# A change to a kernel

A Trainium2 kernel in raw Bass. Each change is traced through the code before it is run; then its result is given, and at the end why.

## The inputs

From the reference program:

~~~python
D_MODEL = 2048
BATCH = 1
SEQ = 128
DEPTH = 1
DEC_BATCH = 1
DEC_SEQ = 512
PAST_LEN = 128
GRID_W = 64
DN_HEADS = 8
DN_DK = 128
DN_DV = 128
DN_CONV = 5
ML_HEADS = 4
ML_DK = 128
ML_DV = 256
CHUNK = 64
N_EXPERTS = 16
EC_CAPACITY = 2
D_EXPERT = 1024
N_MOD = 6
EPS = 1e-6
DN_QK = DN_HEADS * DN_DK
DN_V = DN_HEADS * DN_DV
ML_QK = ML_HEADS * ML_DK
ML_V = ML_HEADS * ML_DV
DN_CONV_CH = 2 * DN_QK + DN_V
IN_SIZES = (DN_QK, DN_QK, DN_V, DN_V, 2 * DN_HEADS, 2 * DN_HEADS,
            ML_QK, ML_QK, ML_V, ML_V, 2 * ML_HEADS, 2 * ML_HEADS,
            D_MODEL, D_MODEL)
D_IN = sum(IN_SIZES)
kernel_name = 'hybrid_deltanet_mlstm_ec_diffusion_step'
_drawn_inputs = setup_inputs
def setup_inputs(seed: int = 0) -> dict:
    key = jax.random.key(seed)
    ks = iter(jax.random.split(key, 40))
    f32 = jnp.float32
    D = D_MODEL
    def nrm(shape, scale):
        return jax.random.normal(next(ks), shape, f32) * scale
    def gain(shape):
        return 1.0 + nrm(shape, 0.02)
    dt = jnp.exp(jax.random.uniform(next(ks), (DEPTH, 2, DN_HEADS), f32, -6.9, -2.3))
    a_init = jax.random.uniform(next(ks), (DEPTH, 2, DN_HEADS), f32, 1.0, 16.0)
    f_bias = jax.random.uniform(next(ks), (DEPTH, 2, ML_HEADS), f32, 3.0, 6.0)
    return {
        'x_prompt': nrm((BATCH, SEQ, D), 1.0),
        'x_sample': nrm((DEC_BATCH, DEC_SEQ, D), 1.0),
        'state_dn': nrm((DEC_BATCH, DEPTH, 2, DN_HEADS, DN_DK, DN_DV), 0.1),
        'state_ml_c': nrm((DEC_BATCH, DEPTH, 2, ML_HEADS, ML_DK, ML_DV), 0.1),
        'state_ml_n': nrm((DEC_BATCH, DEPTH, 2, ML_HEADS, ML_DK), 0.1),
        'state_ml_m': nrm((DEC_BATCH, DEPTH, 2, ML_HEADS), 0.5),
        'c': nrm((DEC_BATCH, D), 1.0),
        'c_ctx': nrm((D,), 1.0),
        'w_mod': nrm((DEPTH, D, N_MOD * D), 0.5 * D ** -0.5),
        'b_mod': nrm((DEPTH, N_MOD * D), 0.02),
        'pre1_gain': gain((DEPTH, D)),
        'w_in': nrm((DEPTH, D, D_IN), D ** -0.5),
        'b_in': nrm((DEPTH, D_IN), 0.02),
        'dn_conv_w': nrm((DEPTH, DN_CONV, DN_CONV_CH), DN_CONV ** -0.5),
        'dn_a_log': jnp.log(a_init),
        'dn_dt_bias': dt + jnp.log(-jnp.expm1(-dt)),
        'dn_onorm': gain((DEPTH, DN_DV)),
        'ml_i_bias': nrm((DEPTH, 2, ML_HEADS), 0.1),
        'ml_f_bias': f_bias,
        'ml_onorm': gain((DEPTH, ML_HEADS, ML_DV)),
        'w_up_a': nrm((DEPTH, DN_V, D), DN_V ** -0.5),
        'w_up_b': nrm((DEPTH, ML_V, D), ML_V ** -0.5),
        'w_out': nrm((DEPTH, D, D), D ** -0.5),
        'post1_gain': gain((DEPTH, D)),
        'pre2_gain': gain((DEPTH, D)),
        'w_router': nrm((DEPTH, D, N_EXPERTS), D ** -0.5),
        'w_gate': nrm((DEPTH, N_EXPERTS, D, D_EXPERT), D ** -0.5),
        'w_up': nrm((DEPTH, N_EXPERTS, D, D_EXPERT), D ** -0.5),
        'w_down': nrm((DEPTH, N_EXPERTS, D_EXPERT, D), D_EXPERT ** -0.5),
        'post2_gain': gain((DEPTH, D)),
    }
def setup_inputs(seed=0):
    import zlib
    import numpy as np
    out = dict(_drawn_inputs(seed))
    spreads = {}
    factors = {'state_ml_c': 2.963,
     'state_ml_n': 4.22,
     'state_ml_m': 2.889,
     'ml_onorm': 4.866,
     'post1_gain': 3.479,
     'post2_gain': 8.0}
    for name, (base, spread) in spreads.items():
        noise = np.random.default_rng([zlib.crc32(name.encode()), seed]).standard_normal(out[name].shape)
        drawn = base * np.exp(spread * noise) if base else spread * noise
        out[name] = jnp.asarray(drawn.astype(out[name].dtype))
    for name, factor in factors.items():
        out[name] = (out[name] * factor).astype(out[name].dtype)
    return out
~~~

## The kernel

This version passes the check below. Parts that the changes do not touch are left out, as marked.

~~~python
from contextlib import ExitStack
import numpy as np
import concourse.bass as bass
from concourse import mybir
ALU = mybir.AluOpType
ACT = mybir.ActivationFunctionType
F32 = mybir.dt.float32
F32R = mybir.dt.float32r
BF16 = mybir.dt.bfloat16
U32 = mybir.dt.uint32
AX = mybir.AxisListType
P = 128
D = 2048
KT = D // P
NP_TOK, NS_TOK = 128, 512
T = NP_TOK + NS_TOK
TT = T // P
GRID_W = 64
ROWS = NS_TOK // GRID_W
H_DN, H_ML, DV_ML = 8, 4, 256
N_EXP, F_EXP = 16, 1024
EXP_SLOTS, EXP_AHEAD = 8, 4
CAP_P, CAP_S = 2 * NP_TOK // N_EXP, 2 * NS_TOK // N_EXP
# ... lines 24 to 28 left out
QK_TILES, V_TILES, PERM_TILES, RASTER_TILES = 16, 8, 16, 48
# ... lines 30 to 52 left out
def wait(eng, sem, value):
    if not (isinstance(value, int) and value == 0):
        eng.wait_ge(sem, value)
class Bank:
    def __init__(self, tensor, filled, emptied, fills):
        self.t, self.filled, self.emptied = tensor, filled, emptied
        self.order = {f: n for n, f in enumerate(fills)}
# ... lines 60 to 68 left out
        self.sem = sem
# ... lines 70 to 86 left out
def col(ap3, t, a, b):
    n = ap3.shape[2]
    return ap3.rearrange("p t n -> p (t n)")[:, bass.ds(t * n + a, b - a)]
# ... lines 90 to 106 left out
HI_SLOTS = 3
# ... lines 108 to 119 left out
FRONT_PLACE = {load: place for place, load in enumerate(FRONT_LOADS)}
def part_number(p, j):
    return 7 * p + j
def phase_front(nc, k):
    def overlay(stack, specs):
        return [stack.enter_context(nc.sbuf_tensor(n, shape, dt)) for n, shape, dt in specs]
    QUARTER = [P, HALF_K, P]
    TOKENS = [P, HALF_K, HALF_T]
    with ExitStack() as mem:
        def sb(name, shape, dt=F32):
            return mem.enter_context(nc.sbuf_tensor(name, shape, dt))
# ... lines 131 to 143 left out
        PARTS = ("x0", "x1", "x2", "x3", "b21", "b12", "b11")
# ... lines 145 to 172 left out
        CV = T + 4
        S_RAW, S_CV = NP_TOK + 6, NP_TOK + 4
        CUT = CHUNKS[0][1] - NP_TOK
# ... lines 176 to 186 left out
        s = {n: k.sem(n) for n in ("chan_in", "const_in", "rowp_in", "cond_ready", "rows_zeroed", "x_rooted", "x_normed",
                                   "x_turned", "mod_used", "mod_copied", "mod_turned", "mod_stored", "a1_ready",
                                   "h_affine", "h_high", "h_low", "win_high", "win_low", "proj_summed", "evac", "conv",
# ... lines 190 to 192 left out
                                   "part_summed", "p1_copied", "out_made", "slot_in", "gated_out")}
        k.rows_out, k.last_stored = k.sem("rows_out"), k.sem("last_stored")
        vec_rows = rows[:, 0:P]
        landed = [k.sem(f"front_landed{b}") for b in range(FRONT_SLOTS)]
# ... lines 197 to 209 stand in the diff
        def columns_of(rows_ap, r0, r1):
            return rows_ap[:, NP_TOK:T].rearrange("p (c r) -> p r c", r=ROWS)[:, r0:r1, :]
        def grid(src):
            return src.rearrange("p (r c) -> p r c", c=GRID_W)
        with nc.Block() as block:
            @block.sync
            def _(sp):
                sp.dma_start(k.chan[:], k.d_chan).then_inc(s["chan_in"], 16)
                sp.dma_start(k.const[:], k.d_const).then_inc(s["const_in"], 16)
                for place, (kind, n) in enumerate(FRONT_LOADS):
                    slot = place % FRONT_SLOTS
                    if place >= FRONT_SLOTS:
                        old, m = FRONT_LOADS[place - FRONT_SLOTS]
                        sp.wait_ge(s["mod_used" if old == "mod" else "win_low"], m + 1)
# ... lines 224 to 236 left out
                sp.wait_ge(s["win_low"], N_CLASSIC - 2)
                load_part(0, T3, "b12_in")
                sp.wait_ge(s["win_low"], N_CLASSIC - 1)
                load_part(0, B11, "b11_in")
                sp.wait_ge(s["win_low"], N_CLASSIC)
# ... lines 242 to 260 left out
            def _(pool):
                pool.memset(rows[:], 0.0)
                pool.drain().then_inc(s["rows_zeroed"], 1)
                for kk in range(KT):
                    pool.wait_ge(s["h_affine"], kk + 1)
                    pool.tensor_copy(k.h_hi[:, :, kk, :], h32[kk % 2][:].rearrange("p (r t) -> p r t", r=2)
                                     ).then_inc(s["h_high"], 1)
                for n in range(N_TILES - 2):
                    p = (n - PAIR_TILE) // 2
                    if n < QK_TILES:
# ... lines 271 to 288 left out
            def _(pe):
# ... lines 290 to 309 left out
                        pe.wait_ge(s["mod_stored"], g)
                    for u in range(4):
                        mm = pe.transpose(mod_turn(g)[:, u * P:(u + 1) * P], rows[:, u * P:(u + 1) * P], k.ident)
                    mm.then_inc(s["mod_turned"], 1)
                def turn_x(kk):
# ... lines 315 to 321 stand in the diff
                    hi, lo = w_hi[1 - b], w_lo[1 - b]
                    for wt, hs in ((hi, (k.h_hi, k.h_lo)), (lo, (k.h_hi,))):
                        for h in hs:
                            for c in range(2):
                                mm = pe.matmul(bank[b][c][:, 0:HALF_T], wt[:, kk, :], h[:, c, kk, :],
                                               start=(kk == 0 and wt is hi and h is k.h_hi),
                                               stop=(kk == KT - 1 and wt is lo))
                    return mm
                def first_products(kk):
                    pe.wait_ge(s["h_low"], kk + 1)
# ... lines 332 to 342 stand in the diff
                    n = i * 4 + (base + u)
                    pe.wait_ge(s["sq"], n + 1)
                    pe.wait_ge(s["root"], n + 1)
                    pe.matmul(k.bank[4][:], k.ones, sq[:, NP_TOK:T], start=True, stop=True)
                    pe.matmul(k.bank[5][:, 0:P], k.ones, sq[:, 0:NP_TOK], start=True, stop=True
                              ).then_inc(s["ones"], 1)
                def part_products(p, j):
                    m = part_number(p, j)
                    pe.wait_ge(s["part_low"], m + 1)
                    hi, lo = part_hi[m % HI_SLOTS], part_lo(p, j)
                    left_hi, left_lo = left[j]
                    for kk in range(HALF_K):
                        for x, (w, a) in enumerate(((hi[:, kk, :], left_hi), (hi[:, kk, :], left_lo),
                                                    (lo[:, kk, :], left_hi))):
# ... lines 357 to 370 left out
                pe.wait_ge(s["win_low"], 1)
                for q in range(KT + 13, 2 * KT):
                    first_products(2 * (q - KT - 13))
                    first_products(2 * (q - KT - 13) + 1)
                    mod_chunk(q)
# ... lines 376 to 391 stand in the diff
                    project(0, 0, o)
                    if o == T_MLQ + 1:
                        pe.wait_ge(s["gates_read"], 1)
                        pe.wait_ge(s["mod_stored"], 2)
# ... lines 396 to 439 left out
            def _(act):
# ... lines 441 to 459 left out
                        cp = act.activation(rows[32 * j:32 * j + 2, :], mod_sum(g)[32 * j:32 * j + 2, :], ACT.Copy)
                    cp.then_inc(s["mod_copied"], 1)
                def affine(kk):
# ... lines 463 to 469 stand in the diff
                    op.then_inc(s["h_affine"], 1)
                def high(o):
                    place = FRONT_PLACE["win", o]
# ... lines 473 to 475 left out
                def to_raw(n):
# ... lines 477 to 479 left out
                    act.activation(raw[b][:, 2:2 + NP_TOK], bank[b][0][:, 0:P], ACT.Identity, bias=bias(n))
# ... lines 481 to 483 left out
                def silu(n, out):
                    act.wait_ge(s["conv"], n + 3)
                    act.activation(out[:, 0:NP_TOK], cv[:, 0:NP_TOK], ACT.Silu)
                    act.activation(out[:, NP_TOK:T], cv[:, S_CV:S_CV + NS_TOK], ACT.Silu).then_inc(s["silu"], 1)
                def roots(n):
# ... lines 489 to 491 left out
                    act.activation(rt[:, 0:NP_TOK], k.bank[5][:, 0:P], ACT.Sqrt, bias=bi, scale=sc)
                    act.activation(rt[:, NP_TOK:T], k.bank[4][:], ACT.Sqrt, bias=bi, scale=sc
# ... lines 494 to 509 left out
                for n in range(1, QK_TILES):
# ... lines 511 to 514 left out
                for n in range(QK_TILES, T_MLQ):
                    to_raw(n)
                    high(n + 2)
                    if n == QK_TILES:
# ... lines 519 to 521 left out
                def to_columns(out, banks, b, r0=0, r1=P):
                    out = out[r0:r1, NP_TOK:T].rearrange("p (c r) -> p r c", r=ROWS)
                    cut = CUT // GRID_W
                    for dst, src in ((out[:, 0:cut, :], banks[0][r0:r1, P:P + CUT]),
                                     (out[:, cut:ROWS, :], banks[1][r0:r1, 0:NS_TOK - CUT])):
                        ev = act.activation(dst, grid(src), ACT.Identity, bias=b)
# ... lines 528 to 530 left out
                act.activation(gm[:, 0:NP_TOK], gate_banks[0][0:48, 0:P], ACT.Identity, bias=bias(GATE_TILE)[0:48])
                act.activation(gm[0:32, NP_TOK:NP_TOK + CUT], gate_banks[0][0:32, P:P + CUT], ACT.Identity,
                               bias=bias(GATE_TILE)[0:32])
                act.activation(gm[0:32, NP_TOK + CUT:T], gate_banks[1][0:32, 0:NS_TOK - CUT], ACT.Identity,
# ... lines 535 to 538 left out
                def s_high(i, out, src):
                    act.wait_ge(s["s_sum"], i + 1)
                    act.activation(out, src, ACT.Copy).then_inc(s["s_high"], 1)
# ... lines 542 to 550 left out
                for o in range(T_MLQ + 1, N_CLASSIC):
# ... lines 552 to 554 left out
                    act.activation(ob[n % 2][:, 0:NP_TOK], bank[b][0][:, 0:P], ACT.Identity, bias=bias(n))
# ... lines 556 to 594 left out
            def _(dve):
# ... lines 596 to 604 left out
                def store_mod(g):
                    dve.wait_ge(s["mod_turned"], g + 1)
                    src = mod_turn(g)[:].rearrange("p (u j c) -> p u j c", u=4, j=4)
                    for part_ in (0, 1) if g < 2 else (g,):
                        j0, jn, m0 = (2 * part_, 2, part_ * KT + 8 * g) if g < 2 else (0, 4, part_ * KT)
                        add = dve.tensor_tensor(
                            k.modT[:, m0:m0 + 4 * jn, :].rearrange("p (j u) c -> p u j c", j=jn),
                            src[:, :, j0:j0 + jn, 0:2],
                            k.chan[:, V_BMOD + m0:V_BMOD + m0 + 4 * jn].rearrange("p (j u) -> p u j", j=jn).unsqueeze(3)
                            .to_broadcast([P, 4, jn, 2]), ALU.add)
                    add.then_inc(s["mod_stored"], 1)
                def first_gain(g):
                    dve.drain()
                    for c in range(2):
                        op = dve.scalar_tensor_tensor(
                            out=k.a1[:, 8 * g:8 * g + 8, c], in0=k.modT[:, KT + 8 * g:KT + 8 * g + 8, c], scalar=1.0,
                            in1=k.chan[:, V_PRE1 + 8 * g:V_PRE1 + 8 * g + 8], op0=ALU.add, op1=ALU.mult)
                    dve.drain().then_inc(s["a1_ready"], 1)
                def h_low(kk):
                    dve.wait_ge(s["h_high"], kk + 1)
                    dve.tensor_tensor(k.h_lo[:, :, kk, :], h32[kk % 2][:].rearrange("p (r t) -> p r t", r=2),
                                      k.h_hi[:, :, kk, :].bitcast(F32), ALU.subtract).then_inc(s["h_low"], 1)
                def low(o):
                    dve.wait_ge(s["win_high"], o + 1)
                    dve.tensor_tensor(w_lo[1 - o % 2][:].rearrange("p k n -> p (k n)"),
                                      ring[FRONT_PLACE["win", o] % FRONT_SLOTS][:],
                                      w_hi[1 - o % 2][:].rearrange("p k n -> p (k n)").bitcast(F32), ALU.subtract
                                      ).then_inc(s["win_low"], 1)
                def convolve(n):
                    dve.wait_ge(s["evac"], n + 3)
                    dve.wait_ge(s["silu"], n + 1)
                    for j in range(5):
                        tap = k.chan[:, V_CONV + 5 * n + j:V_CONV + 5 * n + j + 1]
                        src = raw[n % 2][:, j:j + CV]
                        if j == 0:
                            dve.tensor_scalar(cv[:], src, tap, None, ALU.mult)
                        else:
                            last = dve.scalar_tensor_tensor(out=cv[:], in0=src, scalar=tap, in1=cv[:],
                                                            op0=ALU.mult, op1=ALU.add)
# ... lines 644 to 659 left out
                for kk in range(KT // 2):
                    h_low(kk)
# ... lines 662 to 665 left out
                for kk in range(KT // 2, KT):
                    h_low(kk)
# ... lines 668 to 673 left out
                for n in range(1, QK_TILES):
# ... lines 675 to 678 left out
                for n in range(QK_TILES, T_MLQ):
                    convolve(n)
                    low(n + 2)
                    if n == QK_TILES:
# ... lines 683 to 688 left out
                def s_low(i, lo, hi, src):
                    dve.wait_ge(s["s_high"], i + 1)
                    dve.tensor_tensor(lo, src, full(hi), ALU.subtract).then_inc(s["s_low"], 1)
# ... lines 692 to 717 left out
                combine(s1, full(a_hi[1][0]), full(a_hi[1][1]), ALU.add)
                combine(s1, s1, full(a_lo[1][0]), ALU.add)
                combine(s1, s1, full(a_lo[1][1]), ALU.add).then_inc(s["s_sum"], 1)
# ... lines 721 to 726 left out
                combine(s3_sum[:], s3_sum[:], full(a_lo[0][0]), ALU.add)
# ... lines 728 to 743 left out
                def add_out(out, src, b, other):
                    return dve.scalar_tensor_tensor(out=out, in0=src, scalar=b, in1=other, op0=ALU.add, op1=ALU.add)
                for p in range(N_PAIRS):
# ... lines 747 to 754 left out
                    if p == 0:
                        combine(s4_sum, s4_sum, full(s2_lo[:]), ALU.subtract)
                        combine(s4_sum, s4_sum, full(a_lo[0][1]), ALU.add).then_inc(s["s_sum"], 1)
# ... lines 758 to 800 left out
                    dve.tensor_tensor(c21, shaped(bank_c[:, 0:HALF_T]), c21, ALU.add).then_inc(s["out_made"], 1)
# ... lines 802 to 828 left out
def phase_deltanet(nc, k):
    with ExitStack() as mem:
        def sb(name, shape):
            return mem.enter_context(nc.sbuf_tensor(name, shape, F32))
# ... lines 833 to 841 left out
        S = [[sb(f"S{'ps'[x]}{q}", [P, 4, P]) for q in range(4)] for x in range(2)]
# ... lines 843 to 871 left out
        with nc.Block() as block:
# ... lines 873 to 901 left out
            def _(pool):
# ... lines 903 to 907 left out
                def diagonals(step, tiles, _):
                    for q, d, h0 in QUADS:
                        if not isinstance(step, int):
                            A[q].wait_filled(pool, step + -1, "G")
                        c = d * 8 + h0
                        pool.tensor_tensor(dg[q][:], all_heads(k.ident), per_head(col(k.G[:], tiles[d], c, c + 4), P),
# ... lines 914 to 922 left out
            def _(pe):
                def fill(bank, step, name, args, width=P):
                    bank.wait_free(pe, step, name)
                    for h in range(4):
                        terms = args(h)
                        for n, (lhs, rhs) in enumerate(terms):
# ... lines 929 to 931 left out
                def turn(bank, step, name, src):
                    bank.wait_free(pe, step, name)
                    for h in range(4):
                        mm = pe.transpose(bank.t[:, h * P:(h + 1) * P], src(h), k.ident)
                    mm.then_inc(bank.filled, 1)
                def body(step, tiles, x):
# ... lines 938 to 957 left out
                    for n, s in enumerate(LEVELS[1:], 1):
# ... lines 959 to 988 left out
                for d, lhs in enumerate((k.tri[0], k.tri[1], k.ones)):
# ... lines 990 to 994 left out
            def _(act):
# ... lines 996 to 1007 left out
                def body(step, tiles, x):
# ... lines 1009 to 1013 left out
                    for q, d, h0 in QUADS:
                        A[q].wait_filled(act, step, "G")
                        for h in range(4):
                            c = d * 8 + h0 + h
                            ex = act.activation(DT[q][:, h, :], A[q].t[:, h * P:(h + 1) * P], ACT.Exp,
                                                bias=col(k.nG[:], tiles[d], c, c + 1))
                        ex.then_inc(A[q].emptied, 1)
                    for n, s in enumerate(LEVELS[1:], 1):
# ... lines 1022 to 1034 left out
                    for q, d, h0 in QUADS:
                        A[q].wait_filled(act, step, "P")
                        for h in range(4):
                            c = d * 8 + h0 + h
                            act.activation(vn[q][:, h, :], A[q].t[:, h * P:(h + 1) * P], ACT.Copy,
                                           scale=col(k.beta[:], tiles[d], c, c + 1))
                            ex = act.activation(vs[q][:, h, :], A[q].t[:, h * P:(h + 1) * P], ACT.Copy,
                                                scale=col(k.bw[:], tiles[d], c, c + 1))
# ... lines 1043 to 1045 left out
            def _(dve):
                dve.tensor_tensor(x24[:, :, 0:16], k.gates[:, :, 16:32], all_heads(k.rowp[:, R_DT:R_DT + 16], TT),
                                  ALU.add)
# ... lines 1049 to 1056 left out
                dve.tensor_tensor(k.ci[:], k.gates[:, :, 32:40], all_heads(k.rowp[:, R_IB:R_IB + 8], TT), ALU.add)
                dve.wait_ge(ba, 1)
                dve.scalar_tensor_tensor(out=gg[:], in0=x24[:], scalar=0.0, in1=l24[:], op0=ALU.max, op1=ALU.add)
# ... lines 1060 to 1086 left out
                def body(step, tiles, x):
# ... lines 1088 to 1093 left out
                    for q, d, h0 in QUADS:
                        A[q].wait_filled(dve, step, "KK")
                        A[q].wait_emptied(dve, step, "G")
                        for h in range(4):
                            c = d * 8 + h0 + h
                            op = dve.scalar_tensor_tensor(
                                out=NT[q // 2][:, 1 - d, h, :], in0=A[q].t[:, h * P:(h + 1) * P],
                                scalar=col(k.beta[:], tiles[d], c, c + 1), in1=DT[q][:, h, :],
# ... lines 1102 to 1106 left out
                    for n, s in enumerate(LEVELS):
# ... lines 1108 to 1123 left out
                    for q, d, h0 in QUADS:
# ... lines 1125 to 1127 left out
                        for h in range(4):
                            c = d * 8 + h0 + h
                            o = col(k.o_dn[:], tiles[d], (h0 + h) * P, (h0 + h + 1) * P)
                            op = dve.scalar_tensor_tensor(out=o, in0=B[q].t[:, h * P:(h + 1) * P],
                                                          scalar=col(k.eG[:], tiles[d], c, c + 1), in1=o,
                                                          op0=ALU.mult, op1=ALU.add)
# ... lines 1134 to 1137 left out
                        for h in range(4):
                            c = d * 8 + h0 + h
                            op = dve.scalar_tensor_tensor(out=R[q][:, h, :], in0=A[q].t[:, h * P:(h + 1) * P],
                                                          scalar=col(k.neg_eG[:], tiles[d], c, c + 1),
                                                          in1=vtok[q][:, h, :], op0=ALU.mult, op1=ALU.add)
                        op.then_inc(A[q].emptied, 1)
                    dve.drain()
                    for q, d, h0 in QUADS:
# ... lines 1146 to 1148 left out
                        o = col(k.o_dn[:], tiles[d], h0 * P, (h0 + 4) * P)
                        dve.tensor_tensor(o, o, A[q].t[:], ALU.add).then_inc(A[q].emptied, 1)
                        B[q].wait_filled(dve, step, "S")
                        for h in range(4):
                            c = d * 8 + h0 + h
                            op = dve.scalar_tensor_tensor(out=S[x][q][:, h, :], in0=S[x][q][:, h, :],
                                                          scalar=col(k.eT[:], tiles[d], c, c + 1),
                                                          in1=B[q].t[:, h * P:(h + 1) * P], op0=ALU.mult, op1=ALU.add)
# ... lines 1157 to 1163 left out
def phase_mlstm(nc, k):
    DA = DV_ML + 1
    with ExitStack() as mem:
        def sb(name, shape):
            return mem.enter_context(nc.sbuf_tensor(name, shape, F32))
# ... lines 1169 to 1173 left out
        nu = dirs("numerator", [P, 4, DA])
        S = [dirs(f"C{'ps'[x]}", [P, 4, DA]) for x in range(2)]
        m = [dirs(f"m{'ps'[x]}", [P, 4]) for x in range(2)]
        M, nM, mx, nMl, inter, enm, carry, wS, rden, bM = (
            dirs(n, [P, 4]) for n in ("M", "negM", "maxC", "negMend", "inter", "exp_neg_m", "carry", "wend",
                                      "rden", "bM"))
        bank = [{f: Bank(k.bank[4 * d + n], k.sem(f"ml{f}_filled{d}"), k.sem(f"ml{f}_emptied{d}"), M_FILLS[f])
                 for n, f in enumerate("ABCD")} for d in range(2)]
        landed2 = [[k.sem(f"ml_landed{b}_{d}") for d in range(2)] for b in range(2)]
# ... lines 1183 to 1188 stand in the diff
        def steps(eng, body):
            body(0, (0, 0), 0, 0, 1)
            with eng.Fori(0, (TT - 1) // 2) as i:
                body(i * 2 + 1, (i * 2 + 1, i * -2 + (TT - 1)), 1, 1, i + 1)
                body(i * 2 + 2, (i * 2 + 2, i * -2 + (TT - 2)), 1, 0, i + 2)
        def gate(t3, tiles, d, h=None):
            a, b = (4 * d, 4 * d + 4) if h is None else (4 * d + h, 4 * d + h + 1)
            return col(t3[:], tiles[d], a, b)
        with nc.Block() as block:
            @block.sync
            def _(sp):
# ... lines 1200 to 1205 left out
                for d in range(2):
                    sp.dma_start(S[1][d][:, :, 0:DV_ML], k.d_smc[d].rearrange("h p n -> p h n")).then_inc(state_in, 16)
                    for h in range(4):
                        sp.dma_start(S[1][d][:, h, DV_ML:DA], k.d_smn[d, h:h + 1, :].rearrange("a p -> p a")
# ... lines 1210 to 1220 left out
                for d in range(2):
                    sp.dma_start(k.o_smc[d].rearrange("h p n -> p h n"), S[0][d][:, :, 0:DV_ML]).then_inc(state_out, 16)
                    for h in range(4):
                        sp.dma_start(k.o_smn[d, h:h + 1, :].rearrange("a p -> p a"), S[0][d][:, h, DV_ML:DA]
# ... lines 1225 to 1228 left out
            def _(pool):
# ... lines 1230 to 1234 left out
                pool.memset(k.o_ml[:], 0.0)
                pool.drain().then_inc(o_zeroed, 1)
                def body(step, tiles, x, buf, loads):
                    for d in range(2):
                        if not isinstance(step, int):
# ... lines 1240 to 1244 left out
            def _(pe):
                pe.wait_ge(s[0]["ready"], 1)
                def body(step, tiles, x, buf, loads):
                    staged = staged2[buf]
                    for d in range(2):
# ... lines 1250 to 1255 left out
                        for n, f in enumerate("BC"):
# ... lines 1257 to 1302 left out
            def _(act):
                act.wait_ge(s[0]["ready"], 1)
                def body(step, tiles, x, buf, loads):
                    for d in range(2):
                        b = bank[d]
                        b["A"].wait_filled(act, step, "kT")
                        if not isinstance(step, int):
                            act.wait_ge(s[d]["kw"], step)
                        act.activation(ktok[d][:], h4(b["A"].t[:]), ACT.Copy).then_inc(b["A"].emptied, 1)
                        for n, f in enumerate("BC"):
                            b[f].wait_filled(act, step, ("v01", "v23")[n])
                            act.activation(vtok[d][:, 2 * n:2 * n + 2, 0:DV_ML],
                                           b[f].t[:].rearrange("p (h n) -> p h n", h=2), ACT.Copy
                                           ).then_inc(b[f].emptied, 1)
                    for d in range(2):
                        b = bank[d]
                        b["D"].wait_filled(act, step, "Mbc")
                        if not isinstance(step, int):
# ... lines 1321 to 1328 left out
                        for t4 in (inter, enm, carry, wS):
                            act.activation(t4[d][:], t4[d][:], ACT.Exp)
                        act.drain().then_inc(s[d]["scalars"], 1)
                    for h in range(4):
# ... lines 1333 to 1338 stand in the diff
                        act.activation(square[:, h, :], col(k.o_dn[:], tiles[0], h * P, (h + 1) * P), ACT.Square,
                                       accum_out=col(k.dn_ms[:], tiles[0], h, h + 1))
                steps(act, body)
                act.drain()
                act.activation(k.dn_rs[:], k.dn_ms[:], ACT.Sqrt, bias=k.eps, scale=1.0 / P).then_inc(dn_rooted, 1)
            @block.vector
            def _(dve):
                dve.wait_ge(s[0]["ready"], 1)
                for d in range(2):
# ... lines 1348 to 1362 stand in the diff
                        b["D"].wait_filled(dve, step, "Cbc")
                        dve.tensor_reduce(mx[d][:], h4(b["D"].t[:]), AX.X, ALU.max).then_inc(b["D"].emptied, 1)
                        dve.drain()
                        dve.tensor_tensor(M[d][:], mx[d][:], m[x][d][:], ALU.max)
                        dve.drain()
                        dve.tensor_scalar(nM[d][:], M[d][:], -1.0, None, ALU.mult)
                        dve.tensor_tensor(inter[d][:], m[x][d][:], M[d][:], ALU.subtract)
                        dve.tensor_tensor(bM[d][:], M[d][:], gate(k.b_ml, tiles, d), ALU.add)
                        dve.drain()
                        dve.tensor_scalar(enm[d][:], bM[d][:], -1.0, None, ALU.mult)
# ... lines 1373 to 1379 stand in the diff
                        dve.tensor_tensor(carry[d][:], m[x][d][:], nMl[d][:], ALU.add)
                        dve.tensor_tensor(wS[d][:], gate(k.ci, tiles, d), nMl[d][:], ALU.add)
                        dve.drain().then_inc(s[d]["expo"], 1)
                        dve.tensor_tensor(m[x][d][:], gate(k.b_tot, tiles, d), nMl[d][:], ALU.subtract)
# ... lines 1384 to 1389 stand in the diff
                        dve.tensor_scalar(wS[d][:], wS[d][:], K_SCALE, None, ALU.mult)
                        dve.drain()
                        dve.tensor_tensor(kw[d][:], ktok[d][:], per_head(wS[d][:], P), ALU.mult
                                          ).then_inc(s[d]["kw"], 1)
                    for h in range(4):
                        for d in range(2):
# ... lines 1396 to 1399 left out
                            dve.tensor_tensor(nu[d][:, h, :], nu[d][:, h, :], b[fp].t[:, 0:DA], ALU.add
                                              ).then_inc(b[fp].emptied, 1)
                    for h in range(4):
                        for d in range(2):
                            f = bank[d]["BC"[h % 2]]
                            f.wait_filled(dve, step, f"S{h}")
                            dve.scalar_tensor_tensor(out=S[x][d][:, h, :], in0=S[x][d][:, h, :],
                                                     scalar=carry[d][:, h:h + 1], in1=f.t[:, 0:DA],
                                                     op0=ALU.mult, op1=ALU.add).then_inc(f.emptied, 1)
# ... lines 1409 to 1411 left out
                    for d in range(2):
                        dve.tensor_tensor(rden[d][:].unsqueeze(2), nu[d][:, :, DV_ML:DA], nu[d][:, :, DV_ML:DA], ALU.mult)
                        dve.tensor_scalar(mx[d][:].unsqueeze(2), nu[d][:, :, DV_ML:DA], -1.0, None, ALU.mult)
                    dve.drain()
                    for d in range(2):
                        dve.tensor_tensor(rden[d][:].unsqueeze(2), nu[d][:, :, DV_ML:DA], mx[d][:].unsqueeze(2), ALU.max)
                    dve.drain()
                    for d in range(2):
                        dve.tensor_tensor(rden[d][:], rden[d][:], enm[d][:], ALU.max)
                    dve.drain()
                    for d in range(2):
                        dve.reciprocal(rden[d][:], rden[d][:])
# ... lines 1424 to 1430 stand in the diff
    with ExitStack() as mem:
        def sb(name, shape):
            return mem.enter_context(nc.sbuf_tensor(name, shape, F32))
        square = k.ybT.rearrange("p k t -> p (k t)").rearrange("p (t h n) -> p t h n", t=TT, h=H_ML)
# ... lines 1435 to 1443 left out
        with nc.Block() as block:
# ... lines 1445 to 1457 left out
            def _(act):
                for t in range(TT):
                    for h in range(H_ML):
                        act.activation(square[:, t, h, :], k.o_ml[:, t, h * DV_ML:(h + 1) * DV_ML], ACT.Square,
                                       accum_out=ml_ms[:, t, h:h + 1])
                act.drain()
                act.activation(ml_rs[:], ml_ms[:], ACT.Sqrt, bias=k.eps, scale=1.0 / DV_ML).then_inc(ml_rooted, 1)
# ... lines 1465 to 1468 left out
                for t in range(TT):
                    for h in range(H_ML):
                        v = k.o_ml[:, t, h * DV_ML:(h + 1) * DV_ML]
# ... lines 1472 to 1474 left out
            def _(dve):
# ... lines 1476 to 1478 left out
                def gate(b, t):
                    y, g = ((k.yaT, k.z_gate), (k.ybT, k.mo_gate))[b]
                    for half in range(2):
                        dve.wait_ge(turned, 2 * TT * b + 2 * t + half + 1)
                        src, cs = h4(bank(b, t, half)[:]), slice(4 * half, 4 * half + 4)
                        if b == 1 and t > 0:
                            w0, wn = (t - 1) * (P // ROWS), P // ROWS
                            for j in range(4):
                                def raster(a):
                                    return a[:, 4 * half + j, NP_TOK:T].rearrange("p (r c) -> p c r", r=ROWS)[
                                        :, w0:w0 + wn, :]
                                op = dve.tensor_tensor(raster(y), src[:, j, :].rearrange("p (c r) -> p c r", r=ROWS),
                                                       raster(g), ALU.mult)
                        else:
                            tokens = slice(t * P, (t + 1) * P)
                            op = dve.tensor_tensor(y[:, cs, tokens], src, g[:, cs, tokens], ALU.mult)
# ... lines 1495 to 1507 left out
            def _(pe):
                for b, (o, scaled) in enumerate(((k.o_dn, dn_scaled), (k.o_ml, ml_scaled))):
# ... lines 1510 to 1521 left out
PARTS = ((0, 3 * P), (3 * P, T))
# ... lines 1523 to 1527 left out
def phase_merge(nc, k):
    def overlay(stack, specs):
        return [stack.enter_context(nc.sbuf_tensor(n, shape, dt)) for n, shape, dt in specs]
    with ExitStack() as mem:
# ... lines 1532 to 1582 left out
        with nc.Block() as block:
# ... lines 1584 to 1595 left out
            def _(pool):
                pool.memset(zero[:], 0.0)
                pool.drain()
                for n in range(FIRST_TILES):
                    if n >= 2:
                        pool.wait_ge(s["read"], n - 1)
                    for j, t0 in enumerate((T_GA, T_GB)):
# ... lines 1603 to 1627 left out
            def _(pe):
                def merge_tile(n):
# ... lines 1630 to 1634 left out
                    for kk in range(KT):
# ... lines 1636 to 1638 left out
                        for wt, ys in ((wh, (y_hi, y_lo)), (wl, (y_hi,))):
                            for yy in ys:
                                for c, (lo, hi) in enumerate(PARTS):
                                    mm = pe.matmul(banks[c][:, 0:hi - lo], wt[:, kk, :], yy[c][:, kk, :],
# ... lines 1643 to 1647 left out
                def out_tile(n):
# ... lines 1649 to 1652 left out
                    for i, t in enumerate(GROUPS[part]):
# ... lines 1654 to 1657 left out
                        for j in range(4):
# ... lines 1659 to 1661 left out
                            hi, lo = y_hi[part][:, kk, i * P:(i + 1) * P], y_lo[part][:, kk, i * P:(i + 1) * P]
                            pe.matmul(out, hi, wh[:, j, :], start=(kk == 0), stop=False)
                            pe.matmul(out, hi, wl[:, j, :], start=False, stop=False)
                            mm = pe.matmul(out, lo, wh[:, j, :], start=False, stop=(kk == KT - 1))
# ... lines 1666 to 1722 left out
            def _(act):
# ... lines 1724 to 1728 left out
                def split(kk, part):
                    lo, hi = PARTS[part]
# ... lines 1731 to 1823 left out
            def _(dve):
# ... lines 1825 to 1828 left out
                def split(kk, part):
                    lo, hi = PARTS[part]
                    return dve.tensor_tensor(y_lo[part][:, kk, :], y[:, kk, lo:hi], y_hi[part][:, kk, :].bitcast(F32),
                                             ALU.subtract)
                def merge(n):
# ... lines 1834 to 1842 left out
                    dve.tensor_tensor(y[:, n, :], gated[0][:], gated[1][:], ALU.add).then_inc(s["merged"], 1)
                    dve.drain()
                def means(group):
                    a, b = GROUPS[group][0], GROUPS[group][-1] + 1
                    dve.wait_ge(s["evicted"], 12 if group == 0 else N_FILLS)
                    dve.tensor_reduce(mean[:, a:b], ssq[:, a:b, :], AX.X, ALU.add).then_inc(s["meaned"], 1)
# ... lines 1849 to 1859 left out
                def add_x(t):
                    dve.wait_ge(x_in[t % 2], 16 * (t // 2 + 1))
                    dve.tensor_tensor(xb[t % 2][:], xb[t % 2][:], y2[:, t, :], ALU.add).then_inc(s["x1_done"], 1)
# ... lines 1863 to 1970 left out
def load_expert_tile(k, sp, n):
    e, j = divmod(n, EXP_TILES)
    if j < GU_TILES:
        half, which, part = j // 8, j // 4 % 2, j % 4
        src = (k.d_wgate, k.d_wup_e)[which][e * 8 + 4 * half + part]
    else:
        c, half = DOWN_ORDER[j - GU_TILES]
        src = k.d_wdown[e * 8 + 2 * c + half]
    sp.dma_start(k.expert_ring[:, n % EXP_SLOTS], src.rearrange("p k n -> p (k n)")
                 ).then_inc(k.expert_landed[n % EXP_SLOTS], 16)
def phase_experts(nc, k):
    NSLOT, NSPLIT = EXP_SLOTS, EXP_AHEAD
    FT = F_EXP // P
    HALF = 512
    ALL = N_EXP * EXP_TILES
    with ExitStack() as mem:
        def sb(name, shape, dt=F32):
            return mem.enter_context(nc.sbuf_tensor(name, shape, dt))
        w, landed = k.expert_ring, k.expert_landed
        with ExitStack() as early:
            places = [early.enter_context(nc.sbuf_tensor(n, [P, 4, HALF], F32R)) for n in (
# ... lines 1992 to 2018 left out
        with nc.Block() as block:
# ... lines 2020 to 2039 left out
            def _(pool):
# ... lines 2041 to 2046 left out
                for e in range(N_EXP):
# ... lines 2048 to 2053 left out
                    pool.indirect_dma_start(k.d_y[:, :], bass.IndirectOffsetOnAxis(ap=k.idx[:, e:e + 1], axis=0),
                                            ye[e % 2][:], None, compute_op=ALU.add).then_inc(s["scattered"], 16)
                pool.wait_ge(s["scattered"], 16 * N_EXP)
            @block.tensor
            def _(pe):
# ... lines 2059 to 2076 left out
                def three(out, a_hi, a_lo, n, q, first, last):
                    hi, lo = w_hi[n][:, q, :], w_lo[n][:, q, :]
# ... lines 2079 to 2179 left out
            def _(dve):
# ... lines 2181 to 2226 left out
                def finish(t, parts):
# ... lines 2228 to 2230 left out
                    for cs in parts:
                        dve.scalar_tensor_tensor(out=x1[:, t, cs], in0=gained(t)[:, cs], scalar=rstd[:, t:t + 1],
                                                 in1=x1[:, t, cs], op0=ALU.mult, op1=ALU.add).then_inc(added, 1)
# ... lines 2234 to 2240 left out
def build(nc, ins, outs):
    with ExitStack() as ctx:
# ... lines 2243 to 2250 left out
        def sb(stack, name, shape, dt=F32):
            return stack.enter_context(nc.sbuf_tensor(name, shape, dt))
# ... lines 2253 to 2255 left out
        k.bank = [ctx.enter_context(nc.psum_tensor(f"bank{b}", [P, 512], F32)) for b in range(8)]
# ... lines 2257 to 2287 left out
            k.o_ml = sb(front, "o_ml", [P, TT, 1024])
# ... lines 2289 to 2321 left out
    kk, n = w.shape
# ... lines 2323 to 2328 left out
    e, kk, n = w.shape
# ... lines 2330 to 2382 left out
~~~

## The check

Each version is built for the chip and then run in the instruction-level simulator with its race detector on. The run must end, and the outputs must be finite and agree with the reference within bounds. A version can fail by a data race, a semaphore race, a deadlock, NaN or inf, wrong values, a read of memory that it has not written, or a refusal by the build. The simulator fills memory that was never written with NaN and refuses most reads of bytes that still belong to an earlier tile.

## Change 1, to the kernel above

~~~diff
--- before.py
+++ after.py
@@ -197,13 +197,13 @@
         x_landed = [k.sem(f"x_landed{t}") for t in range(TT)]
         stored = k.proj_stored = [k.sem(f"proj_stored{b}") for b in range(2)]
         bank = [[k.bank[2 * b], k.bank[2 * b + 1]] for b in range(2)]
-        x_sample, x_prompt = k.bank[4:6], k.bank[6:8]
+        x_sample, x_prompt = k.bank[4:6], [k.bank[6][:, P * b:P * (b + 1)] for b in range(2)]
         bank_a, bank_c, bank_d, bank_b = k.bank[2], k.bank[3], k.bank[0], k.bank[1]
         part_bank = {B11: bank_a, T3: bank_c, T1: bank_d, T2: bank_b, B21: bank_a, T4: bank_c, B22: bank_d}
         def mod_sum(g):
-            return k.bank[3 * g] if g < 2 else k.bank[7 - 2 * (g % 2)]
+            return k.bank[7 * g] if g < 2 else k.bank[7 - 2 * (g % 2)]
         def mod_turn(g):
-            return k.bank[2] if g < 2 else k.bank[6]
+            return k.bank[2 + 5 * g] if g < 2 else k.bank[6]
         def wait_landed(eng, place):
             eng.wait_ge(landed[place % FRONT_SLOTS], 16 * (place // FRONT_SLOTS + 1))
         GROUP_END = {(KT * (g + 1) - EARLY_MODS - 1) // len(MOD_AFTER): g for g in range(2, MOD_GROUPS)}
@@ -315,7 +315,7 @@
                     if kk >= 2:
                         pe.wait_ge(s["h_affine"], kk - 1)
                     for t in range(TT):
-                        out = x_prompt[kk % 2][:, 0:P] if t == 0 else x_sample[kk % 2][:, (t - 1) * P:t * P]
+                        out = x_prompt[kk % 2] if t == 0 else x_sample[kk % 2][:, (t - 1) * P:t * P]
                         mm = pe.transpose(out, x_tok[:, t, kk * P:(kk + 1) * P], k.ident)
                     mm.then_inc(s["x_turned"], 1)
                 def products(b, kk):
@@ -332,11 +332,14 @@
                     mm = products(0, kk)
                     if kk == KT - 1:
                         mm.then_inc(s["proj_summed"], 1)
-                def project(i, per, base):
+                def second_products(kk):
+                    pe.wait_ge(s["h_low"], kk + 1)
+                    products(1, kk)
+                def project(i, per, base, kk0=0):
                     o = i * per + base
                     pe.wait_ge(s["win_low"], o + 1)
                     pe.wait_ge(s["evac"], o + 1)
-                    for kk in range(KT):
+                    for kk in range(kk0, KT):
                         mm = products(base % 2, kk)
                     mm.then_inc(s["proj_summed"], 1)
                 def sum_squares(i, base, u):
@@ -376,16 +379,21 @@
                 first_products(6)
                 first_products(7)
                 turn_mod(1)
+                pe.wait_ge(s["win_low"], 2)
                 for kk in range(KT // 2, KT):
                     turn_x(kk)
                     if kk >= KT // 2 + 2:
                         first_products(kk - 2)
+                    second_products(kk - KT // 2)
                 for kk in range(KT - 2, KT):
                     first_products(kk)
-                with pe.Fori(0, QK_TILES // 4) as i:
+                for u in range(4):
+                    project(0, 4, 1 + u, KT // 2 if u == 0 else 0)
+                    sum_squares(0, 0, u)
+                with pe.Fori(0, QK_TILES // 4 - 1) as i:
                     for u in range(4):
-                        project(i, 4, 1 + u)
-                        sum_squares(i, 0, u)
+                        project(i + 1, 4, 1 + u)
+                        sum_squares(i + 1, 0, u)
                 for o in range(QK_TILES + 1, N_CLASSIC):
                     if 17 <= o < 25:
                         mod_chunk(2 * KT + o - 17)
@@ -463,7 +471,7 @@
                     act.wait_ge(s["x_turned"], kk + 1)
                     if kk >= 2:
                         act.wait_ge(s["h_low"], kk - 1)
-                    for c, (src, lo, hi) in enumerate(((x_prompt[kk % 2][:, 0:P], 0, NP_TOK),
+                    for c, (src, lo, hi) in enumerate(((x_prompt[kk % 2], 0, NP_TOK),
                                                        (x_sample[kk % 2][:], NP_TOK, T))):
                         op = act.activation(h32[kk % 2][:, lo:hi], src, ACT.Identity,
                                             bias=k.modT[:, kk, c:c + 1], scale=k.a1[:, kk, c:c + 1])
@@ -1183,6 +1191,7 @@
         sems = ("ready", "dgC", "dgM", "max", "expo", "scalars", "kw", "nu", "den")
         s = [{n: k.sem(f"ml_{n}{d}") for n in sems} for d in range(2)]
         state_in, state_out, prompt_done = k.sem("ml_state_in"), k.sem("ml_state_out"), k.sem("ml_prompt_done")
+        o_added = [k.sem(f"ml_o_added{d}") for d in range(2)]
         o_zeroed, gates_in, dn_rooted = k.sem("ml_o_zeroed"), k.sem("bo_gates_in"), k.sem("dn_rooted")
         square = sb("dn_square", [P, H_DN, P])
         END = (P - 1, 0)
@@ -1333,6 +1342,8 @@
                         for d in range(2):
                             fq = "BC"[h % 2]
                             bank[d][fq].wait_filled(act, step, f"NQ{h}")
+                            if h == 0 and not isinstance(step, int):
+                                act.wait_ge(o_added[d], step)
                             act.activation(nu[d][:, h, :], bank[d][fq].t[:, 0:DA], ACT.Copy,
                                            scale=inter[d][:, h:h + 1]).then_inc(bank[d][fq].emptied, 1)
                     for h in range(H_DN):
@@ -1348,15 +1359,14 @@
                     dve.tensor_copy(m[1][d][:], k.rowp[:, R_M0 + 4 * d:R_M0 + 4 * d + 4])
                 dve.drain()
                 places = [(step, (TT - step) % TT) for step in range(TT)]
-                def outputs(step):
+                def outputs(step, d):
                     if step == 0:
                         dve.wait_ge(o_zeroed, 1)
-                    for d in range(2):
-                        for h in range(4):
-                            o = col(k.o_ml[:], places[step][d], h * DV_ML, (h + 1) * DV_ML)
-                            dve.scalar_tensor_tensor(out=o, in0=nu[d][:, h, 0:DV_ML], scalar=rden[d][:, h:h + 1],
-                                                     in1=o, op0=ALU.mult, op1=ALU.add)
-                        dve.drain()
+                    for h in range(4):
+                        o = col(k.o_ml[:], places[step][d], h * DV_ML, (h + 1) * DV_ML)
+                        dve.scalar_tensor_tensor(out=o, in0=nu[d][:, h, 0:DV_ML], scalar=rden[d][:, h:h + 1],
+                                                 in1=o, op0=ALU.mult, op1=ALU.add)
+                    dve.drain().then_inc(o_added[d], 1)
                 def body(step, tiles, x):
                     for d in range(2):
                         b = bank[d]
@@ -1373,7 +1383,7 @@
                         dve.tensor_tensor(dgM[d][:], all_heads(k.ident), per_head(nM[d][:], P), ALU.mult
                                           ).then_inc(s[d]["dgM"], 1)
                     if step > 0:
-                        outputs(step - 1)
+                        outputs(step - 1, 0)
                     for d in range(2):
                         b = bank[d]
                         b["D"].wait_emptied(dve, step, "Mbc")
@@ -1384,6 +1394,8 @@
                         b["A"].wait_filled(dve, step, "QK")
                         dve.scalar_tensor_tensor(out=PT[d][:], in0=h4(b["A"].t[:]), scalar=K_SCALE, in1=ET[d][:],
                                                  op0=ALU.mult, op1=ALU.mult).then_inc(b["A"].emptied, 1)
+                    if step > 0:
+                        outputs(step - 1, 1)
                     for d in range(2):
                         dve.wait_ge(s[d]["scalars"], step + 1)
                         bank[d]["A"].wait_emptied(dve, step, "kT")
@@ -1424,7 +1436,8 @@
                     dve.drain()
                 for step in range(TT):
                     body(step, places[step], min(step, 1))
-                outputs(TT - 1)
+                for d in range(2):
+                    outputs(TT - 1, d)
                 dve.wait_ge(dn_rooted, 1)
                 dve.reciprocal(k.dn_rs[:], k.dn_rs[:])
 def phase_branch_outputs(nc, k):
~~~

### Trace

1. Hunks in order.
- `x_prompt` goes from banks 6 and 7 to two 128-column views of bank 6. `mod_sum(1)` moves from bank 3 to 7, and `mod_turn(1)` from bank 2 to 7.
- `turn_x` (PE) writes `x_prompt[kk % 2]` directly.
- `second_products(kk)` is new and accumulates tile 1 into banks 2 and 3. `project` gains `kk0`.
- PE waits `win_low` 2 before the second x loop, runs eight `second_products` there, peels four tiles, and shortens the Fori to 3 trips with `i + 1`.
- `affine` (ACT) reads the new views.
- mLSTM gets semaphores `o_added[0..1]`. ACT waits on them before rewriting `nu`. DVE splits `outputs` by direction and moves d=1 after the `PT` products. The tail loops over d.

2. Tile 1 coverage. `second_products(kk - KT // 2)` for kk = 8..15 gives k indices 0..7. `project(0, 4, 1, 8)` gives 8..15. `start=(kk == 0 and wt is hi and h is k.h_hi)` fires at index 0 and `stop` at index 15. Tile 0's group is open meanwhile in banks 0 and 1, and tile 1's in banks 2 and 3, so neither start flag clears the other's bits. `proj_summed` is still raised once per tile.

3. Weights for tile 1. `products(1, kk)` reads `w_hi[0]` and `w_lo[0]`. `low(1)` writes `w_lo[1 - 1 % 2]`, index 0, and raises `win_low` to 2. The new wait covers it. Tile 2 uses the other index, and tile 3 overwrites index 0 only in a later turn.

4. Could `wait_ge(s["win_low"], 2)` deadlock? PE then has yet to issue `turn_x(8)`, and DVE's `h_low(8)` depends on that through `h_affine` and `h_high`. `low(1)` must therefore stand before the loop `for kk in range(KT // 2, KT)` on DVE, and `high(1)` before affine 8 on ACT. Those calls lie in left-out lines 644 to 659 or 662 to 665, and 494 to 509. The printed loops call `low(n + 2)` from tile n, so tiles 0 and 1 are prefetched before them, but the exact place is not printed. No finding.

5. Banks 2 and 3 before the first `second_products`. `mod_turn(0)` is bank 2, read by DVE `store_mod(0)`. That precedes `first_gain(0)`, whose drain raises `a1_ready`. The affine step reads `k.a1`, then `h_high`, then `h_low`, and `second_products(0)` waits `h_low` 1. Bank 3 no longer holds `mod_sum(1)`. Ordered.

6. Bank 7. `mod_sum(1)` accumulates chunks there while `turn_x` runs, which is why prompt view 1 left it. `turn_mod(1)` transposes from `rows`, which ACT filled by copying `mod_sum(1)`, so the overwrite must follow `mod_copied`; that wait is in left-out lines. `store_mod(1)` reads bank 7 and then feeds a1 for kk >= 8. The next writer is `mod_sum(2)`, also bank 7, from o = 17, after all the h_low values. Ordered through the same chain.

7. Loop indices. Peeled u = 0..3 gives tiles 1..4. Fori trips 0, 1, 2 give `i + 1` = 1..3 and tiles 5..16. `sum_squares` gives n = 0..3, then 4..15. These equal the former sequence. `base % 2` still matches tile parity.

8. Bank 6. PE's `turn_x(kk)` writes columns 0:128 for even kk and 128:256 for odd kk. ACT's `affine(kk)` reads the same columns. Is PE's write for kk ordered against ACT's read for kk - 1 in the other half? The guard is `pe.wait_ge(s["h_affine"], kk - 1)`. For kk = 2 it needs value 1, so only affine(0) is complete. Affine(1) may then be reading columns 128:256 of bank 6 while the transpose for kk = 2 writes columns 0:128. Formerly kk = 1 used bank 7 and kk = 2 bank 6.

9. Does another wait close it in the second loop? Between `turn_x(9)` and `turn_x(10)` PE runs `second_products(1)`, which needs `h_low` 2. `turn_x(10)` needs `h_affine` 9, meaning affine(8) is done. Affine(9) is covered by neither. At kk = 15, `turn_x(15)` needs `h_affine` 14, so affine(13) is done and affine(14) is free to run. The preceding `first_products(12)` waits `h_low` 13, covering affine up to 12. The product matmuls only delay PE; they are not an order.

10. Does a disjoint column range save it? The Trainium skill's PSUM page states that TensorE writing and ScalarE reading one bank × quadrant at once raise a collision even at disjoint columns, and that guarding must be by bank. Both accesses span 128 partitions, so every quadrant is shared. At kk = 2 the two can start nearly together: completion of affine(0) releases the PE wait, and ACT goes next to affine(1), whose first access is the prompt view. Chunk products in left-out lines may shift this in time, but the printed waits do not order it. This is a bank conflict.

11. `x_sample` stays in banks 4 and 5 by parity, so kk against kk - 1 falls in different banks and kk against kk - 2 is covered by `h_affine`. Only the prompt views lost this property.

12. mLSTM, `nu`. At step 1, DVE's `outputs(0, 1)` reads `nu[1]` after `PT`. ACT rewrites `nu[1][:, 0, :]` only after `act.wait_ge(o_added[1], 1)`, raised by the drain ending that outputs call. At step 4 ACT waits 4, which `outputs(3, d)` supplies. ACT step 0 is an int and skips the wait. Heads 1..3 follow head 0 on ACT. Each semaphore ends at 5, raised by DVE alone.

13. mLSTM, cycle. ACT waits `o_added[1]` after its scalars stage. DVE reaches `outputs(step - 1, 1)` after QK and ET, both produced before NQ, and before its own `scalars` wait. No loop closes. `rden[1]` is rewritten only at the end of the step, and `enm`, `mx`, `M` are not read by `outputs`. The two directions' adds into `o_ml` run on DVE with a drain between them. `o_zeroed` is waited in the d=0 call first.

14. Two semaphores are added; the total cannot be formed from the printed lines. No SBUF growth.

15. Ranking: the only fault shown is the shared bank 6 of steps 8 to 10, met in the first phase at kk = 2 and possible at later kk. It depends on the checker treating a bank as one unit. The placement of `low(1)` remains an unseen risk of deadlock. The mLSTM part closes. The forecast is a PE write against an ACT read in bank 6.

Verdict before the run: it fails with a data race (chance of passing: 40 in 100).

### Result

The version failed with a data race.

~~~text
PsumBankConflict: PSUM bank conflict (core 0): Activation READ(bank6) and the earlier PE WRITE(bank6) both use PSUM bank 6, partitions 0-31, and nothing orders them: the earlier instruction is PE instruction #94 and engine Activation is only synchronized with PE instructions through #89.
Prior Instruction I-927 :  PE Matmult out=[dt.float32@bank6_set+128:[[512, 128], [1, 128]]] in=[dt.float32@const_set:[[1664, 128], [1, 128]], dt.float32@x_tok_set+128:[[10240, 128], [1, 128]]] start_tensor_calc=True stop_tensor_calc=True is_transpose=True tile_size=(128, 128) tile_position=(0, 0) 
Current Instruction I-9038 : ACT Activation wait:S[x_turned]>=1 out=[dt.float32@h_shifted0_set:[[640, 128], [1, 128]]] in=[dt.float32@bank6_set:[[512, 128], [1, 128]], dt.float32@modT_set:[[192, 128], [1, 1]], dt.float32@a1_set:[[32, 128], [1, 1]], 0] func=ActivationFunctionType.Identity 
~~~

## Trying a fix

Steps 8 to 10 found it. The message catches it one turn earlier: PE #94 writes `bank6_set+128` for kk = 1 while I-9038, in affine(0), reads bank 6, ordered only through #89. Separate banks are needed: 3 while kk < 8, then 7 after `store_mod(1)`.

~~~diff
--- before.py
+++ after.py
@@ -198,5 +198,7 @@
         stored = k.proj_stored = [k.sem(f"proj_stored{b}") for b in range(2)]
         bank = [[k.bank[2 * b], k.bank[2 * b + 1]] for b in range(2)]
-        x_sample, x_prompt = k.bank[4:6], [k.bank[6][:, P * b:P * (b + 1)] for b in range(2)]
+        x_sample = k.bank[4:6]
+        def x_prompt(kk):
+            return k.bank[6 if kk % 2 == 0 else 3 if kk < KT // 2 else 7][:, 0:P]
         bank_a, bank_c, bank_d, bank_b = k.bank[2], k.bank[3], k.bank[0], k.bank[1]
         part_bank = {B11: bank_a, T3: bank_c, T1: bank_d, T2: bank_b, B21: bank_a, T4: bank_c, B22: bank_d}
@@ -315,6 +317,8 @@
                     if kk >= 2:
                         pe.wait_ge(s["h_affine"], kk - 1)
+                    if kk == KT // 2 + 1:
+                        pe.wait_ge(s["mod_stored"], 2)
                     for t in range(TT):
-                        out = x_prompt[kk % 2] if t == 0 else x_sample[kk % 2][:, (t - 1) * P:t * P]
+                        out = x_prompt(kk) if t == 0 else x_sample[kk % 2][:, (t - 1) * P:t * P]
                         mm = pe.transpose(out, x_tok[:, t, kk * P:(kk + 1) * P], k.ident)
                     mm.then_inc(s["x_turned"], 1)
@@ -472,5 +476,5 @@
                     if kk >= 2:
                         act.wait_ge(s["h_low"], kk - 1)
-                    for c, (src, lo, hi) in enumerate(((x_prompt[kk % 2], 0, NP_TOK),
+                    for c, (src, lo, hi) in enumerate(((x_prompt(kk), 0, NP_TOK),
                                                        (x_sample[kk % 2][:], NP_TOK, T))):
                         op = act.activation(h32[kk % 2][:, lo:hi], src, ACT.Identity,
~~~

Neighbouring turns now use different banks. Bank 3 passes to tile 1 after `first_products(7)`, whose `h_low` 8 covers affine(7). Bank 7 is rewritten at kk = 9 after `mod_stored` 2, which affine(8) needs anyway through `first_gain(1)`, so that wait should close no cycle. No semaphore or space is added. The unseen place of `low(1)` could still turn `win_low` 2 into a deadlock; passing is somewhat more likely. Chance of passing: 71 in 100.

The patched version passed the check.

The pass confirms that moving the odd views off bank 6 cures the fault, and that neither `mod_stored` 2 nor `win_low` 2 deadlocks; no chip run was made. "Separate banks are needed" is too strong: a wait on `h_affine` kk before the prompt transpose would also order one bank. The patch gives up bank 6 alone for prompt views and adds one PE wait, which bank 7 needs. `first_gain(1)` rests on a left-out call.

## Why change 1 failed

PSUM is guarded by bank and 32-partition quadrant, not by address. The Trainium skill's PSUM page gives that rule, and the message applies it. Before the change the odd turns wrote bank 7, so the guard two turns back, and none at kk = 1, was enough. A chip would be harmed too: the page says that such an overlap raises `PSUM_COLLISION` even on disjoint columns, and the reads can return wrong data.

The trace in hindsight. Steps 8 to 10 decided it, with the right cause, though their first example came one turn late: `turn_x(1)` has no `h_affine` wait at all. Step 15 is false in "met in the first phase at kk = 2": it is met at kk = 1. The patched version keeps the `win_low` 2 wait, the bank 7 reuse by `mod_turn(1)` and the mLSTM hunks, so the points weighed in steps 4, 6 and 13 raise no failure there. Steps 4, 5 and 6 leaned on left-out lines.

To carry over. When double-buffered PSUM regions are packed into column halves of one bank, on the same partition quadrants, recheck every wait between the matmul engine and the reader by bank, starting from the first trip, since a guard two trips back no longer suffices.
